# A change to a kernel

A Trainium2 kernel in raw Bass. Each change is traced through the code before it is run; then its result is given, and at the end why.

## The inputs

From the reference program:

~~~python
D_MODEL = 1024
BATCH = 1
SEQ = 128
DEPTH = 1
DEC_BATCH = 1
DEC_SEQ = 1024
PAST_LEN = 128
GRID_W = 64
MLA_HEADS = 8
QK_NOPE = 64
QK_ROPE = 32
V_DIM = 64
Q_LORA = 384
KV_LORA = 256
ROPE_BASE = 10000.0
Q_BLOCK = 128
HG_HEADS = 4
HG_DK = 128
HG_DV = 128
HG_WIDTH = HG_HEADS * HG_DV
HG_CHUNK = 16
D_FF = 2816
CONV_W = 3
EPS = 1e-6
IN_SPLITS = [Q_LORA, KV_LORA, QK_ROPE,
             HG_HEADS * HG_DK,
             HG_HEADS * HG_DK,
             HG_HEADS * HG_DK,
             HG_WIDTH,
             HG_WIDTH,
             D_MODEL,
             D_MODEL]
D_IN = sum(IN_SPLITS)
kernel_name = 'mla_hgrn2_convglu_prefix_diffusion_step'
_drawn_inputs = setup_inputs
def setup_inputs(seed: int = 0) -> dict:
    key = jax.random.key(seed)
    ks = iter(jax.random.split(key, 40))
    def nrm(shape, scale):
        return jax.random.normal(next(ks), shape, jnp.float32) * scale
    def gain(shape):
        return 1.0 + nrm(shape, 0.02)
    D = D_MODEL
    return {
        'x_prompt': nrm((BATCH, SEQ, D), 1.0),
        'x_sample': nrm((DEC_BATCH, DEC_SEQ, D), 1.0),
        'cache_ckv': nrm((DEC_BATCH, DEPTH, PAST_LEN, KV_LORA), 1.0),
        'cache_krope': nrm((DEC_BATCH, DEPTH, PAST_LEN, QK_ROPE), 1.0),
        'state_hgrn_fwd': nrm((DEC_BATCH, DEPTH, HG_HEADS, HG_DK, HG_DV), 0.3),
        'state_hgrn_bwd': nrm((DEC_BATCH, DEPTH, HG_HEADS, HG_DK, HG_DV), 0.3),
        'c': nrm((DEC_BATCH, D), 1.0),
        'c_ctx': nrm((D,), 1.0),
        'w_mod': nrm((DEPTH, D, 6 * D), D ** -0.5),
        'b_mod': nrm((DEPTH, 6 * D), 0.01),
        'g_mix': gain((DEPTH, D)),
        'w_in': nrm((DEPTH, D, D_IN), D ** -0.5),
        'g_q': gain((DEPTH, Q_LORA)),
        'w_uq': nrm((DEPTH, Q_LORA, MLA_HEADS * (QK_NOPE + QK_ROPE)), Q_LORA ** -0.5),
        'g_kv': gain((DEPTH, KV_LORA)),
        'w_ukv': nrm((DEPTH, KV_LORA, MLA_HEADS * (QK_NOPE + V_DIM)), KV_LORA ** -0.5),
        'w_mla_o': nrm((DEPTH, MLA_HEADS * V_DIM, D), (MLA_HEADS * V_DIM) ** -0.5),
        'lb_param': nrm((DEPTH + 1, 2, HG_HEADS * HG_DK), 0.5),
        'g_hg': gain((DEPTH, HG_WIDTH)),
        'w_hg_o': nrm((DEPTH, HG_WIDTH, D), HG_WIDTH ** -0.5),
        'w_out': nrm((DEPTH, D, D), D ** -0.5),
        'g_ffn': gain((DEPTH, D)),
        'w_ffn_in': nrm((DEPTH, D, 2 * D_FF), D ** -0.5),
        'conv_w': nrm((DEPTH, CONV_W, D_FF), CONV_W ** -0.5),
        'conv_b': nrm((DEPTH, D_FF), 0.01),
        'w_ffn_out': nrm((DEPTH, D_FF, D), D_FF ** -0.5),
        'g_final': gain((D,)),
    }
def setup_inputs(seed=0):
    import zlib
    import numpy as np
    out = dict(_drawn_inputs(seed))
    spreads = {}
    factors = {'cache_ckv': 8.0,
     'cache_krope': 8.0,
     'state_hgrn_fwd': 49.656,
     'state_hgrn_bwd': 49.599,
     'b_mod': 3.693,
     'g_mix': 3.286,
     'g_q': 8.0,
     'g_kv': 8.585,
     'g_hg': 8.0,
     'g_ffn': 4.082,
     'conv_b': 36.405,
     'g_final': 7.73}
    for name, (base, spread) in spreads.items():
        noise = np.random.default_rng([zlib.crc32(name.encode()), seed]).standard_normal(out[name].shape)
        drawn = base * np.exp(spread * noise) if base else spread * noise
        out[name] = jnp.asarray(drawn.astype(out[name].dtype))
    for name, factor in factors.items():
        out[name] = (out[name] * factor).astype(out[name].dtype)
    return out
~~~

## The kernel

This version passes the check below. Parts that the changes do not touch are left out, as marked.

~~~python
import numpy as np
import concourse.bass as bass
from concourse import mybir
from contextlib import ExitStack
F32 = mybir.dt.float32
F32R = mybir.dt.float32r
I32 = mybir.dt.int32
ACT = mybir.ActivationFunctionType
ALU = mybir.AluOpType
AX = mybir.AxisListType
P = 128
D = 1024
KD = D // P
TL, TC = 1024, 128
NT = TL + TC
# ... lines 16 to 62 left out
class WeightStream:
    def __init__(self, nc, arena, sems, tag):
# ... lines 65 to 69 left out
        self.hi_ready = sems("w_hi_ready")
# ... lines 71 to 77 left out
    def split_hi(self, act, s, arrived, c, free=True, size=KD * P):
# ... lines 79 to 83 left out
        act.activation(out, flat, ACT.Copy).then_inc(self.hi_ready, 1)
    def split_lo(self, pool, s, c, free=True, size=KD * P):
        pool.wait_ge(self.hi_ready, c + 1)
        flat = [t[s][:, :, :].rearrange("p k n -> p (k n)")[:, 0:size] for t in (self.lo, self.raw, self.hi)]
        pool.tensor_tensor(flat[0], flat[1], flat[2], ALU.subtract).then_inc(self.lo_ready, 1)
def gemm_chunk(pe, psum, w_hi, w_lo, x_hi, x_lo, kts, before=None):
    last = None
# ... lines 91 to 100 left out
class Norm:
    def __init__(self, arena, sems, tag, cst, kts, width, rb=None):
        self.cst, self.kts, self.width = cst, kts, width
# ... lines 104 to 130 left out
    def act_std(self, act, psum):
        act.wait_ge(self.sums_ready, 1)
        act.activation(self.stat[:, 0:TILES], psum[:, 0:TILES], ACT.Sqrt, scale=1.0 / self.width,
# ... lines 134 to 147 left out
class Apply:
    def __init__(self, arena, sems, tag, rb, rb_ready=None):
# ... lines 150 to 153 left out
        self.hi_ready = sems(f"{tag}_hi_ready")
# ... lines 155 to 169 left out
    def act(self, act, k, parts):
# ... lines 171 to 173 left out
        last.then_inc(self.hi_ready, 1)
    def pool(self, pool, k, parts):
        pool.wait_ge(self.hi_ready, k + 1)
# ... lines 177 to 409 left out
def schedule():
# ... lines 411 to 416 left out
    for h in range(HH):
# ... lines 418 to 421 left out
        for lv in range(LEVELS + 1):
            at[a + 1 + lv].append(("L", h, lv))
        for r, kind in ((9, "X"), (10, "U"), (12, "O"), (13, "S"), (14, "R")):
# ... lines 425 to 465 left out
def stage_project(nc, io, cst, base, upper, x_t, rb, h_hi, h_lo, after_x, low, up):
    with ExitStack() as ctx:
# ... lines 468 to 528 left out
        def bank(n, width=CH):
            return psum[:, n, 0:width]
# ... lines 531 to 546 left out
        with nc.Block() as block:
            @block.sync
            def _(sp):
# ... lines 550 to 568 left out
                def item(kind, h):
                    if kind == "L" and h == 0:
                        sp.wait_ge(mod_ps, MODS)
                    if kind == "L":
# ... lines 573 to 595 left out
                for s in range(SLOTS):
# ... lines 597 to 599 left out
                    for kind, h, lv in SCHEDULE[s]:
                        if kind == "mod" and h + 2 < MODS:
                            load_mod(h + 2)
                        if kind == "L" and lv != 1:
# ... lines 604 to 629 left out
            def _(pe):
# ... lines 631 to 670 left out
                def item(kind, h, lv):
# ... lines 672 to 687 left out
                    if kind == "L":
# ... lines 689 to 756 left out
                    if kind == "S":
# ... lines 758 to 800 left out
            def _(act):
# ... lines 802 to 835 left out
                def item(kind, h, lv):
# ... lines 837 to 873 left out
                    if kind == "S":
# ... lines 875 to 988 left out
            def _(dve):
# ... lines 990 to 1017 left out
                def item(kind, h, lv):
# ... lines 1019 to 1037 left out
                    if kind == "L":
# ... lines 1039 to 1087 left out
                    if kind == "S":
                        dve.wait_ge(std_ready, h + 1)
                        dve.reciprocal(ostat[:, TILES:2 * TILES], ostat[:, 0:TILES]).then_inc(rstd_ready, 1)
                    if kind == "R":
                        dve.wait_ge(gated_ready, 3 * h + 3)
                        dve.wait_ge(rb_ps, h + 1)
                        for g in range(3):
                            cols = slice(g * CH, (g + 1) * CH)
                            last = dve.tensor_tensor(gate[h % 2][:, cols], bank(rb_bank(g)), gate[h % 2][:, cols], ALU.mult)
                        last.then_inc(out_ready, 1)
                    if kind == "kv_square":
                        for k in range(2):
                            norm_kv.dve_add(dve, k)
                    if kind == "kv_sums":
                        norm_kv.dve_rstd(dve)
                    if kind == "cache":
                        dve.wait_ge(cache_t, 1)
                        dve.tensor_copy(ckv_t[:, :, :], psum[:, 3, 0:256].rearrange("p (k n) -> p k n", k=2)).then_inc(cache_copied, 1)
                        dve.tensor_copy(key[r, TL:KEY_CTX], psum[r, 3, 256:384])
                        dve.tensor_copy(out_kr[:, :], psum[:, 3, 384:384 + ROPE]).then_inc(outs, 1)
                        dve.tensor_tensor(key[r, 0:TL], pkr[96:128, 0:TL], rope[96:128, 0:TL], ALU.mult)
                        dve.tensor_tensor(key[r, KEY_CTX:NK], pkr[96:128, TL:NT], rope[96:128, TL:NT], ALU.mult)
                        dve.tensor_tensor(pkr[r, :], pkr[r, :], rope[r, :], ALU.mult).then_inc(rot_part, 1)
                        dve.wait_ge(rot_part, 1)
                        dve.tensor_tensor(key[r, 0:TL], key[r, 0:TL], pkr[r, 0:TL], ALU.add)
                        dve.tensor_tensor(key[r, KEY_CTX:NK], key[r, KEY_CTX:NK], pkr[r, TL:NT], ALU.add).then_inc(key_ready, 1)
                    if kind in ("kv_apply", "q_apply"):
                        norm, first, done, name = (norm_kv, 3, 0, "g_kv") if kind == "kv_apply" else (norm_q, 0, 2, "g_q")
                        dve.wait_ge(norm.rb_ready, 1)
                        for k in range(norm.kts):
                            y = pqkv[:, first + k, :]
                            dve.tensor_tensor(y, y, norm.rb[:, :], ALU.mult).then_inc(scaled, 1)
                            dve.wait_ge(scaled, done + k + 1)
                            dve.tensor_scalar(y, y, cst.a(name, k), None, ALU.mult).then_inc(y_ready, 1)
                    if kind == "key":
                        dve.wait_ge(key_hi, 1)
                        for b in range(2):
                            dve.tensor_tensor(low.k_lo[b][r, :], key[r, :], low.k_hi[b][r, :], ALU.subtract)
                    if kind == "ckv_out":
                        dve.wait_ge(ckv_out_t, 1)
                        dve.tensor_copy(out_ckv[:, :], psum[:, 3, 0:256]).then_inc(outs, 1)
                    if kind == "q_square":
                        for k in range(3):
                            norm_q.dve_add(dve, k)
                    if kind == "q_sums":
                        norm_q.dve_rstd(dve)
                for k in range(KD):
                    app.dve(dve, k, x_t[:, k, :], [(a, b, cst.gain_mix[:, k, g:g + 1], cst.mod[:, k, g:g + 1])
                                                   for g, (a, b) in enumerate(GROUPS)])
                dve.tensor_tensor(sel[:, 0:2], cst.ident[:, 0:2], cst.ident[:, 32:34], ALU.add)
                dve.tensor_tensor(sel[:, 2:4], cst.ident[:, 64:66], cst.ident[:, 96:98], ALU.add).then_inc(sel_step, 1)
                dve.wait_ge(sel_step, 1)
                dve.tensor_tensor(sel[:, 0:2], sel[:, 0:2], sel[:, 2:4], ALU.add).then_inc(sel_step, 1)
                for s in range(SLOTS):
                    evict(s)
                    for kind, h, lv in SCHEDULE[s]:
                        if kind == "mod_t" and h == MODS - 1:
                            dve.wait_ge(modt_ps, MODS)
                            dve.tensor_tensor(cst.mod[:, 2 * KD:6 * KD, :], psum[:, 5, 0:8 * MODS].rearrange("p (j g) -> p j g", g=2),
                                              cst.cols_a[:, 2 * KD:6 * KD].unsqueeze(2).to_broadcast([P, 4 * KD, 2]),
                                              ALU.add).then_inc(mod_ready, 1)
                            dve.wait_ge(mod_ready, 1)
                            make_gain(dve, cst, cst.gain_ffn, 4 * KD, "g_ffn", gain_done)
                        item(kind, h, lv)
def stage_b_units():
    units = [("k", 0, u) for u in range(3)] + [("v", t, 0) for t in range(10)]
    units += [("k", 1, u) for u in range(3)]
    for h in range(HEADS):
        units += [("q", h, u) for u in range(3)]
        if h in (2, 4):
            units += [("k", h // 2 + 1, u) for u in range(3)]
    return units
B_UNITS = stage_b_units()
B_AT = {unit: n for n, unit in enumerate(B_UNITS)}
TOP_UNITS = tuple(("M", u) for u in range(16)) + (("P", 0), ("P", 1), ("C", 0), ("T", 0))
FIRST_TOPS = {}
for _n in range(len(TOP_UNITS)):
    FIRST_TOPS.setdefault(B_UNITS[B_AT["q", 2, 0] + 4 + (_n // 2 if _n < 12 else _n - 6)], []).append(_n)
HEAD_ITEMS = (
    ("L", 0), ("H", 0), ("S", 2), ("L", 1), ("V", 0), ("M", 0), ("M", 1),
    ("S", 3), ("L", 2), ("M", 2), ("M", 3), ("V", 1), ("M", 4), ("M", 5),
    ("S", 4), ("L", 3), ("M", 6), ("M", 7), ("V", 2), ("M", 8), ("M", 9),
    ("S", 5), ("L", 4), ("M", 10), ("M", 11), ("V", 3), ("M", 12), ("M", 13),
# ... lines 1171 to 1178 stand in the diff
UQ_PARTS = (slice(0, 2), slice(2, HEADS))
class HeadTops:
    def __init__(self, sems, low, cst, q_hi, tops, maxima, mx_hi, mx_lo, banks, order):
        self.low, self.cst, self.banks = low, cst, banks
        self.q_hi, self.tops, self.maxima, self.mx_hi, self.mx_lo = q_hi, tops, maxima, mx_hi, mx_lo
        self.order = order
        self.at = {item: n for n, item in enumerate(order)}
        self.full, self.taken = sems("tops_full"), sems("tops_taken")
        self.max_step, self.mx_hi_ready, self.mx_lo_ready = sems("max_step"), sems("mx_hi_ready"), sems("mx_lo_ready")
    def pe(self, pe, h, kind, u):
        n = self.at[h, kind, u]
        if n >= 2:
            pe.wait_ge(self.taken, n - 1)
        ps, low, q = self.banks[n % 2], self.low, self.q_hi[h % 2]
        k = low.k_hi[h % 2]
        if kind == "M":
            t, j = divmod(u, 2)
            last = pe.matmul(ps[:, :], q[0:QH, t * P:(t + 1) * P], k[0:QH, j * 512:(j + 1) * 512], start=True, stop=True)
        if kind == "P":
            for x in range(4):
                t = 4 * u + x
                last = pe.matmul(ps[:, x * P:(x + 1) * P], q[0:QH, t * P:(t + 1) * P], k[0:QH, TL:KEY_CTX], start=True, stop=True)
        if kind == "C":
            last = pe.matmul(ps[:, 0:TC], q[0:QH, TL:NT], k[0:QH, KEY_CTX:NK], start=True, stop=True)
        if kind == "T":
            pe.wait_ge(self.max_step, 2 * h + 2)
            last = pe.transpose(ps[0:TILES, 0:P], self.maxima[:, :], self.cst.ident[:, :])
        last.then_inc(self.full, 1)
    def dve(self, dve, h, kind, u):
        n = self.at[h, kind, u]
        dve.wait_ge(self.full, n + 1)
        ps = self.banks[n % 2]
        if kind == "M":
            t, j = divmod(u, 2)
            dve.tensor_reduce(self.tops[:, t, j:j + 1], ps[:, :], axis=AX.X, op=ALU.max).then_inc(self.taken, 1)
        if kind == "P":
            dve.tensor_reduce(self.tops[:, 4 * u:4 * u + 4, 2:3], ps[:, :].rearrange("p (t n) -> p t n", n=P), axis=AX.X,
                              op=ALU.max).then_inc(self.taken, 1)
        if kind == "C":
            dve.wait_ge(self.taken, n)
            if h > 0:
                dve.wait_ge(self.full, self.at[h - 1, "T", 0] + 1)
            dve.tensor_reduce(self.maxima[:, 0:8], self.tops[:, :, :], axis=AX.X, op=ALU.max).then_inc(self.max_step, 1)
            dve.tensor_reduce(self.maxima[:, 8:9], ps[:, 0:TC], axis=AX.X, op=ALU.max).then_inc(self.max_step, 1)
            dve.wait_ge(self.max_step, 2 * h + 2)
            dve.sem_inc(self.taken, 1)
        if kind == "T":
            dve.wait_ge(self.mx_hi_ready, h + 1)
            dve.scalar_tensor_tensor(self.mx_lo[0:TILES, :], ps[0:TILES, 0:P], -1.0, self.mx_hi[0:TILES, :],
                                     ALU.mult, ALU.subtract).then_inc(self.mx_lo_ready, 1)
            dve.wait_ge(self.mx_lo_ready, h + 1)
            dve.sem_inc(self.taken, 1)
    def act(self, act, h, loaded):
        n = self.at[h, "T", 0]
        act.wait_ge(self.full, n + 1)
        if h > 0:
            act.wait_ge(loaded, 32 * h)
        act.activation(self.mx_hi[0:TILES, :], self.banks[n % 2][0:TILES, 0:P], ACT.Copy, scale=-1.0).then_inc(self.mx_hi_ready, 1)
class UpWeights:
    def __init__(self, nc, offset):
        arena = Arena(nc, offset)
        self.raw = arena("ukv_raw", [P, 2, D])
        self.k_hi, self.k_lo = arena("uk_hi", [P, 2, 512], F32R), arena("uk_lo", [P, 2, 512], F32R)
        self.v_hi, self.v_lo = arena("uv_hi", [P, 2, 512], F32R), arena("uv_lo", [P, 2, 512], F32R)
        self.end = arena.at
    def part(self, x):
        return self.raw[:, :, :].rearrange("p k (h n) -> p (k h) n", n=P)[:, :, 64 * x:64 * x + 64]
    def split_hi(self, act):
        act.activation(self.k_hi[:, :, :].rearrange("p k (h n) -> p (k h) n", n=64), self.part(0), ACT.Copy)
        return act.activation(self.v_hi[:, :, :].rearrange("p k (h n) -> p (k h) n", n=64), self.part(1), ACT.Copy)
    def split_lo(self, pool):
        for x, hi, lo in ((0, self.k_hi, self.k_lo), (1, self.v_hi, self.v_lo)):
            hi, lo = [t[:, :, :].rearrange("p k (h n) -> p (k h) n", n=64) for t in (hi, lo)]
            last = pool.tensor_tensor(lo, self.part(x), hi, ALU.subtract)
        return last
def stage_attention(nc, io, cst, lower, more, low, up):
    with ExitStack() as ctx:
        sems = Signals(nc, ctx, "s4")
        vst_hi = [more(f"vst_hi{i}", [P, 512], F32R) for i in range(3)]
        vst_lo = [more(f"vst_lo{i}", [P, 512], F32R) for i in range(3)]
# ... lines 1259 to 1268 left out
        prob = [lower(f"prob{i}", [P, TL]) for i in range(2)]
        p_hi = [lower(f"p_hi{i}", [P, TL], F32R) for i in range(P_RING)]
        p_lo = [lower(f"p_lo{i}", [P, TL], F32R) for i in range(P_RING)]
# ... lines 1272 to 1277 left out
        ps_s = [ctx.enter_context(nc.psum_tensor(f"ps_s{i}", [P, 2, 512], F32)) for i in range(2)]
        ps_m = [ctx.enter_context(nc.psum_tensor(f"ps_m{i}", [P, 512], F32)) for i in range(2)]
        ps_o = ctx.enter_context(nc.psum_tensor("ps_o", [P, 2, 512], F32))
        ps_oc = ps_s[1][:, 1, 0:TC]
# ... lines 1282 to 1291 left out
        s_full, exp_done, hi_ready = sems("s_full"), sems("exp_done"), sems("hi_ready")
# ... lines 1293 to 1300 left out
        def ring(n):
            x = n % B_RING
            return (*ps_s, ps_o)[x // 2][:, x % 2, :]
# ... lines 1304 to 1307 left out
        def walk(unit, item):
            for kind, x, u in B_UNITS:
# ... lines 1310 to 1312 left out
                if (kind, x, u) == ("q", 0, 2):
                    item("Dk", 0, 0)
                    item("Dq", 0, 0)
                    item("Dv", 0, 0)
# ... lines 1317 to 1319 left out
                if (kind, x, u) == ("q", 3, 2):
                    item("Dk", 0, 1)
# ... lines 1322 to 1324 left out
            item("S", 0, 0)
            item("S", 1, 0)
            item("Dv", 0, 1)
            for h in range(HEADS):
                for kind, u in HEAD_ITEMS:
# ... lines 1330 to 1335 left out
                    elif kind == "S" and u >= 10:
                        if h < HEADS - 1:
                            item("S", u - 10, h + 1)
                    else:
                        item(kind, u, h)
        with nc.Block() as block:
            @block.sync
            def _(sp):
# ... lines 1344 to 1383 left out
                def item(kind, u, h):
                    e = h % 2
                    if kind == "Dk":
# ... lines 1387 to 1389 left out
                    if kind == "Dv":
# ... lines 1391 to 1393 left out
                    if kind == "T":
                        rows = [io["mx"][2 * h + i:2 * h + i + 1, :] for i in range(2)]
                        for ready, row, src in ((top.mx_hi_ready, rows[0], mx_hi), (top.mx_lo_ready, rows[1], mx_lo)):
                            sp.wait_ge(ready, h + 1)
                            sp.dma_start(row.rearrange("o (t n) -> (o t) n", n=P), src[0:TILES, :].bitcast(F32)).then_inc(mx_stored, 16)
                        sp.wait_ge(mx_stored, 32 * (h + 1))
                        for dst, row in zip((q_hi, q_lo), rows):
                            sp.dma_start(dst[e][96:97, :].bitcast(F32), row).then_inc(mx_loaded, 16)
                def store(h):
                    sp.wait_ge(o_read, 2 * h + 2)
                    sp.dma_start(io["o_mla"][h * P:(h + 1) * P, :], o_raw[h % 2][:, :]).then_inc(o_stored[h % 2], 16)
                walk(unit, item)
                store(HEADS - 2)
                store(HEADS - 1)
                for i in range(2):
                    sp.wait_ge(o_stored[i], 16 * HEADS // 2)
            @block.tensor
            def _(pe):
                def unit(kind, x, u):
                    n = B_AT[kind, x, u]
                    a, z = cut(kind, u)
                    ps = ring(n)[:, 0:z - a]
                    if n >= B_RING:
                        pe.wait_ge(u_act, n - B_RING + 1)
                        pe.wait_ge(u_dve, n - B_RING + 1)
                    if kind == "k":
                        cols = slice(x * P, (x + 1) * P)
                        pairs = [(w[:, k, cols], c[:, k, a:z]) for k in range(2)
                                 for w, c in ((up.k_hi, low.c_hi), (up.k_hi, low.c_lo), (up.k_lo, low.c_hi))]
                    if kind == "v":
                        rows = slice(x * P, (x + 1) * P)
                        pairs = [(c[:, k, rows], w[:, k, :]) for k in range(2)
                                 for c, w in ((low.c_hi, up.v_hi), (low.c_lo, up.v_hi), (low.c_hi, up.v_lo))]
                    if kind == "q":
                        if u == 0 and x in (0, 2):
                            pe.wait_ge(uq_ready, x // 2 + 1)
                        cols = slice(x * P, (x + 1) * P)
                        pairs = [(w[:, k, cols], q[:, k, a:z]) for k in range(3)
                                 for w, q in ((uq_hi, low.qn_hi), (uq_hi, low.qn_lo), (uq_lo, low.qn_hi))]
                    for m, (w, c) in enumerate(pairs):
                        last = pe.matmul(ps, w, c, start=(m == 0), stop=(m == len(pairs) - 1))
                    last.then_inc(u_full, 1)
                def item(kind, u, h):
                    e = h % 2
                    if kind in "MPCT":
                        if (kind, u) == ("M", 0):
                            pe.wait_ge(q_hi_ready, h + 1)
                            pe.wait_ge(k_loaded[e], 32 * (h // 2 + 1))
                        top.pe(pe, h, kind, u)
                    if kind == "S":
                        if 10 * h + u >= 2:
                            pe.wait_ge(exp_done, 10 * h + u - 1)
                        if h == 0 and u < 2:
                            pe.wait_ge(u_act, len(B_UNITS))
                            pe.wait_ge(u_dve, len(B_UNITS))
                            pe.wait_ge(fixed_set, 1)
                        if u == 1 and h > 0:
                            pe.wait_ge(o_read, 2 * h)
                        if u == 0:
                            pe.wait_ge(q_lo_ready, h + 1)
                            pe.wait_ge(mx_loaded, 32 * h + 32)
                        parts = ((low.k_hi, q_hi), (low.k_hi, q_lo), (low.k_lo, q_hi))
                        if u == 9:
                            for m, (a, x) in enumerate(parts):
                                last = pe.matmul(ps_s[1][:, 0, 0:TC], a[e][0:QH + 1, KEY_CTX:NK], x[e][0:QH + 1, TL:NT],
                                                 start=(m == 0), stop=(m == 2))
                        else:
                            for j in range(2):
                                for m, (a, x) in enumerate(parts):
                                    last = pe.matmul(ps_s[u % 2][:, j, :], a[e][0:QH + 1, u * P:(u + 1) * P],
                                                     x[e][0:QH + 1, j * 512:(j + 1) * 512], start=(m == 0), stop=(m == 2))
                        last.then_inc(s_full, 1)
                    if kind == "V":
                        pe.wait_ge(*lo_of(h, u))
                        if u == 0:
                            pe.wait_ge(v_loaded[e], 32 * (h // 2 + 1))
                            if h < 2:
                                pe.wait_ge(fixed_v, h + 1)
                            if h > 0:
                                pe.wait_ge(o_read, 2 * h - 1)
                        parts = ((v_hi, p_hi), (v_hi, p_lo), (v_lo, p_hi))
                        for m, (a, x) in enumerate(parts):
                            if u == 9:
                                last = pe.matmul(ps_oc, a[e][:, 9, :], x[9 % P_RING][:, 0:TC], start=(m == 0), stop=(m == 2))
                            else:
                                for j in range(2):
                                    last = pe.matmul(ps_o[:, j, :], a[e][:, u, :], x[u % P_RING][:, j * 512:(j + 1) * 512],
                                                     start=(u == 0 and m == 0), stop=(u == 8 and m == 2))
                        if u >= 8:
                            last.then_inc(o_full, 1)
                walk(unit, item)
            @block.scalar
            def _(act):
                def split_uq_hi(part):
                    heads = UQ_PARTS[part]
                    raw = uq_raw[:, :, :].rearrange("p k (h n) -> p k h n", n=QH)[:, :, heads, :]
                    hi = uq_hi[:, :, :].rearrange("p k (h n) -> p k h n", n=P)[:, :, heads, :]
                    for k in range(3):
                        act.activation(hi[:, k, :, 96:112], raw[:, k, :, 80:96], ACT.Copy, scale=-1.0)
                        act.activation(hi[:, k, :, 112:128], raw[:, k, :, 64:80], ACT.Copy)
                        last = act.activation(hi[:, k, :, 0:96], raw[:, k, :, :], ACT.Copy)
                    last.then_inc(uq_hi_ready, 1)
                def split_uq_rot(part):
                    lo = uq_lo[:, :, :].rearrange("p k (h n) -> p k h n", n=P)[:, :, UQ_PARTS[part], :]
                    act.wait_ge(uq_lo_ready, part + 1)
                    for k in range(3):
                        act.activation(lo[:, k, :, 96:112], lo[:, k, :, 80:96], ACT.Copy, scale=-1.0)
                        last = act.activation(lo[:, k, :, 112:128], lo[:, k, :, 64:80], ACT.Copy)
                    last.then_inc(uq_ready, 1)
                def unit(kind, x, u):
                    n = B_AT[kind, x, u]
                    a, z = cut(kind, u)
                    if n == 4:
                        act.wait_ge(uq_loaded, 16)
                        split_uq_hi(0)
                    if n == 6:
                        split_uq_rot(0)
                        split_uq_hi(1)
                    if n == 13:
                        split_uq_rot(1)
                    act.wait_ge(u_full, n + 1)
                    if kind == "k":
                        if x > 0 and u == 0:
                            act.wait_ge(k_stored, 32 * x)
                        act.activation(kst_hi[:, a:z], ring(n)[:, 0:z - a], ACT.Copy).then_inc(u_act, 1)
                    if kind == "v":
                        if x >= 3:
                            act.wait_ge(v_stored[x % 3], 32 * (x // 3))
                        act.activation(vst_hi[x % 3][:, :], ring(n), ACT.Copy).then_inc(u_act, 1)
                    if kind == "q":
                        if x >= 2 and u == 0:
                            act.wait_ge(q_stored[x % 2], 16 * (x // 2))
                        act.activation(qst[x % 2][0:64, a:z], ring(n)[0:64, 0:z - a], ACT.Copy).then_inc(u_act, 1)
                def item(kind, u, h):
                    e = h % 2
                    if kind == "F":
                        ones = cst.ones[96:97, :].unsqueeze(1).to_broadcast([1, NK // P, P])
                        for x in range(2):
                            row_hi, row_lo = [k[x][96:97, :].rearrange("p (t n) -> p t n", n=P) for k in (low.k_hi, low.k_lo)]
                            act.activation(row_hi, ones, ACT.Copy)
                            last = act.activation(row_lo, ones, ACT.Copy, scale=0.0)
                        last.then_inc(fixed_set, 1)
                        fix_v(0)
                    if kind == "H":
                        act.wait_ge(qf_loaded, 16 * (h + 1))
                        if h >= 2:
                            act.wait_ge(s_full, 10 * (h - 1))
                        act.activation(q_hi[e][0:QH, :], qf[0:QH, :], ACT.Copy).then_inc(q_hi_ready, 1)
                    if kind == "T":
                        top.act(act, h, mx_loaded)
                    if kind == "S":
                        if (h, u) == (0, 0):
                            act.wait_ge(q_roped, 3 * HEADS)
                            act.wait_ge(k_stored, 32 * HEADS // 2)
                        if (h, u) == (0, 4):
                            for i in range(2):
                                act.wait_ge(q_stored[i], 16 * HEADS // 2)
                            fix_v(1)
                        width = TC if u == 9 else TL
                        act.wait_ge(s_full, 10 * h + u + 1)
                        if 10 * h + u >= 2:
                            act.wait_ge(*(lo_of(h, u - 2) if u >= 2 else lo_of(h - 1, u + 8)))
                        src = ps_s[u % 2][:, :, :].rearrange("p j c -> p (j c)")[:, 0:width]
                        act.activation(prob[u % 2][:, 0:width], src, ACT.Exp, scale=SCALE).then_inc(exp_done, 1)
                        act.wait_ge(exp_done, 10 * h + u + 1)
                        act.activation(p_hi[u % P_RING][:, 0:width], prob[u % 2][:, 0:width], ACT.Copy).then_inc(hi_ready, 1)
                    if kind == "V" and u >= 8:
                        act.wait_ge(o_full, 2 * h + u - 7)
                        if u == 8:
                            if h >= 2:
                                act.wait_ge(o_stored[h % 2], 16 * (h // 2))
                            act.activation(o_raw[h % 2][:, 0:TL].rearrange("p (j c) -> p j c", j=2), ps_o[:, :, :],
                                           ACT.Copy).then_inc(o_read, 1)
                        else:
                            act.activation(o_raw[h % 2][:, TL:NT], ps_oc, ACT.Copy).then_inc(o_read, 1)
                def fix_v(x):
                    ones = cst.ones[:, 0:64].unsqueeze(1).to_broadcast([P, 10, 64])
                    act.activation(v_hi[x][:, :, 0:64], ones, ACT.Copy)
                    act.activation(v_lo[x][:, :, 0:64], ones, ACT.Copy, scale=0.0).then_inc(fixed_v, 1)
                walk(unit, item)
            @block.vector
            def _(dve):
                r = slice(64, 96)
                def unit(kind, x, u):
                    n = B_AT[kind, x, u]
                    a, z = cut(kind, u)
                    if kind in "kv":
                        dve.wait_ge(u_act, n + 1)
                    if kind == "k":
                        if x > 0 and u == 0:
                            dve.wait_ge(k_stored, 32 * x)
                        dve.tensor_tensor(kst_lo[:, a:z], ring(n)[:, 0:z - a], kst_hi[:, a:z], ALU.subtract).then_inc(u_dve, 1)
                    if kind == "v":
                        if x >= 3:
                            dve.wait_ge(v_stored[x % 3], 32 * (x // 3))
                        dve.tensor_tensor(vst_lo[x % 3][:, :], ring(n), vst_hi[x % 3][:, :], ALU.subtract).then_inc(u_dve, 1)
                    if kind == "q":
                        dve.wait_ge(u_full, n + 1)
                        if x >= 2 and u == 0:
                            dve.wait_ge(q_stored[x % 2], 16 * (x // 2))
                        if x >= 1:
                            dve.wait_ge(q_roped, 3 * (x - 1) + u + 1)
                        dve.tensor_tensor(qst[x % 2][r, a:z], ring(n)[r, 0:z - a], low.rope[r, a:z], ALU.mult).then_inc(rope_part, 1)
                        dve.tensor_tensor(part[r, a:z], ring(n)[96:128, 0:z - a], low.rope[96:128, a:z], ALU.mult).then_inc(u_dve, 1)
                def item(kind, u, h):
                    if kind in "MPCT":
                        top.dve(dve, h, kind, u)
                    if kind == "L" and u not in POOL_LO:
                        width = TC if u == 9 else TL
                        dve.wait_ge(hi_ready, 10 * h + u + 1)
                        dve.tensor_tensor(p_lo[u % P_RING][:, 0:width], prob[u % 2][:, 0:width], p_hi[u % P_RING][:, 0:width],
                                          ALU.subtract).then_inc(lo_dve, 1)
                walk(unit, item)
            @block.gpsimd
            def _(pool):
                r = slice(64, 96)
                def split_uq_lo(part):
                    heads = UQ_PARTS[part]
                    raw = uq_raw[:, :, :].rearrange("p k (h n) -> p k h n", n=QH)[:, :, heads, :]
                    hi, lo = [t[:, :, :].rearrange("p k (h n) -> p k h n", n=P)[:, :, heads, 0:QH] for t in (uq_hi, uq_lo)]
                    pool.wait_ge(uq_hi_ready, part + 1)
                    for k in range(3):
                        last = pool.tensor_tensor(lo[:, k, :, :], raw[:, k, :, :], hi[:, k, :, :], ALU.subtract)
                    last.then_inc(uq_lo_ready, 1)
                def unit(kind, x, u):
                    n = B_AT[kind, x, u]
                    a, z = cut(kind, u)
                    if kind == "q":
                        pool.wait_ge(rope_part, 3 * x + u + 1)
                        pool.wait_ge(u_dve, n + 1)
                        if (x, u) == (2, 0):
                            pool.wait_ge(q_lo_ready, 1)
                        pool.tensor_tensor(qst[x % 2][r, a:z], qst[x % 2][r, a:z], part[r, a:z], ALU.add).then_inc(q_roped, 1)
                def item(kind, u, h):
                    e = h % 2
                    if kind == "G":
                        pool.wait_ge(q_hi_ready, h + 1)
                        if h == 0:
                            pool.wait_ge(q_roped, 6)
                        pool.tensor_tensor(q_lo[e][0:QH, :], qf[0:QH, :], q_hi[e][0:QH, :], ALU.subtract).then_inc(q_lo_ready, 1)
                    if kind == "L" and u in POOL_LO:
                        pool.wait_ge(hi_ready, 10 * h + u + 1)
                        pool.tensor_tensor(p_lo[u % P_RING][:, :], prob[u % 2][:, :], p_hi[u % P_RING][:, :],
                                           ALU.subtract).then_inc(lo_pool, 1)
                split_uq_lo(0)
                split_uq_lo(1)
                walk(unit, item)
def stage_merge(nc, io, cst, arena, m_hi, m_lo, partial):
    with ExitStack() as ctx:
        sems = Signals(nc, ctx, "s6")
        KB = KD // 2
        x_hi = [arena(f"{x}_hi", [P, KB, NT], F32R) for x in ("hg", "mla")]
        x_lo = [arena(f"{x}_lo", [P, KB, NT], F32R) for x in ("hg", "mla")]
        w_raw = [arena(f"s6_w_raw{s}", [P, KB, P]) for s in range(2)]
        w_hi = [arena(f"s6_w_hi{s}", [P, KB, P], F32R) for s in range(2)]
        w_lo = [arena(f"s6_w_lo{s}", [P, KB, P], F32R) for s in range(2)]
        rows = [arena(f"o_rows{i}", [P, NT]) for i in range(2)]
        den = [arena(f"o_den{i}", [P, NT]) for i in range(2)]
        gates = [arena(f"merge_gates{i}", [P, NT]) for i in range(2)]
        y = [arena(f"merge_y{i}", [P, NT]) for i in range(2)]
        psum = [ctx.enter_context(nc.psum_tensor(f"s6_psum{i}", [P, 4, 512], F32)) for i in range(2)]
        w_loaded, w_hi_ready, w_lo_ready = [sems(f"w_loaded{s}") for s in range(2)], sems("w_hi_ready"), sems("w_lo_ready")
        x_loaded, x_hi_ready, x_lo_ready = [sems(f"x_loaded{i}") for i in range(2)], sems("x_hi_ready"), sems("x_lo_ready")
        den_loaded, logs, inverse, quotient = [sems(f"den_loaded{i}") for i in range(2)], sems("logs"), sems("inverse"), sems("quotient")
        g_loaded, bank_ps = [sems(f"g_loaded{i}") for i in range(2)], sems("bank_product")
        gated, y_ready, hi_ready, lo_ready = sems("gated"), sems("y_ready"), sems("hi_ready"), sems("lo_ready")
        weights = [io[name].rearrange("(k p) n -> p k n", p=P) for name in ("w_hg_o", "w_mla_o")]
        CHUNKS_M = 2 * KD
        with nc.Block() as block:
            @block.sync
            def _(sp):
                def load_w(c):
                    half, n = divmod(c, KD)
                    if c >= 2:
                        sp.wait_ge(w_lo_ready, c - 1)
                    sp.dma_start(w_raw[c % 2][:, :, :], weights[half][:, :, n * P:(n + 1) * P]).then_inc(w_loaded[c % 2], 16)
                def load_gate(c):
                    half, n = divmod(c, KD)
                    if c >= 2:
                        sp.wait_ge(gated, 3 * (c - 1))
                    at = (n + (KD if half == 0 else 0)) * P
                    sp.dma_start(gates[c % 2][:, :], io["gates"][at:at + P, :]).then_inc(g_loaded[c % 2], 16)
                def load_x(k):
                    if k >= 2:
                        sp.wait_ge(x_lo_ready, k - 1)
                    if k < KB:
                        sp.dma_start(rows[k % 2][:, :], io["o_hg"][k * P:(k + 1) * P, :]).then_inc(x_loaded[k % 2], 16)
                        return
                    for half in range(2):
                        at = (2 * (k - KB) + half) * P
                        to = slice(half * VD, (half + 1) * VD)
                        sp.dma_start(den[k % 2][to, :], io["o_mla"][at:at + VD, :]).then_inc(den_loaded[k % 2], 16)
                        sp.dma_start(rows[k % 2][to, :], io["o_mla"][at + VD:at + P, :]).then_inc(x_loaded[k % 2], 16)
                load_w(0)
                load_x(0)
                load_x(1)
                load_w(1)
                load_gate(0)
                load_x(2)
                load_x(3)
                load_gate(1)
                for c in range(2, CHUNKS_M):
                    load_w(c)
                    if KB <= c + 2 < KD:
                        load_x(c + 2)
                    load_gate(c)
            @block.scalar
            def _(act):
                def split_w(c):
                    act.wait_ge(w_loaded[c % 2], 16 * (c // 2 + 1))
                    if c >= 2:
                        act.wait_ge(bank_ps, 3 * (c - 1))
                    act.activation(w_hi[c % 2][:, :, :], w_raw[c % 2][:, :, :], ACT.Copy).then_inc(w_hi_ready, 1)
                def split_x(k):
                    half, n = divmod(k, KB)
                    if half == 0:
                        act.wait_ge(x_loaded[k % 2], 16 * (k // 2 + 1))
                    else:
                        act.wait_ge(quotient, n + 1)
                    act.activation(x_hi[half][:, n, :], rows[k % 2][:, :], ACT.Copy).then_inc(x_hi_ready, 1)
                def invert(n):
                    act.wait_ge(den_loaded[n % 2], 32 * (n // 2 + 1))
                    act.activation(den[n % 2][:, :], den[n % 2][:, :], ACT.Ln).then_inc(logs, 1)
                    act.wait_ge(logs, n + 1)
                    act.activation(den[n % 2][:, :], den[n % 2][:, :], ACT.Exp, scale=-1.0).then_inc(inverse, 1)
                def split_y(n):
                    act.wait_ge(y_ready, n + 1)
                    act.activation(m_hi[:, n, :], y[n % 2][:, :], ACT.Copy).then_inc(hi_ready, 1)
# ... lines 1722 to 1736 left out
            def _(pool):
# ... lines 1738 to 1741 left out
                def split_y(n):
                    pool.wait_ge(hi_ready, n + 1)
# ... lines 1744 to 1813 left out
def flat_pieces(j):
    if j < 2:
        return [(LAT0 + j * CH, j * CH, CH)]
    return [(LAT0 + 2 * CH, 2 * CH, TL - 2 * CH), (CTX0, TL, TC)]
# ... lines 1818 to 1823 left out
def stage_out_ffn(nc, io, cst, base, m_hi, m_lo, h_hi, h_lo):
    with ExitStack() as ctx:
# ... lines 1826 to 1889 left out
        with nc.Block() as block:
# ... lines 1891 to 1958 left out
            def _(act):
# ... lines 1960 to 1987 left out
                def u_split(g, x):
                    act.wait_ge(v_taken, 6 * g + 3 * x + 3)
                    dst = u_hi[:, x, :] if g < LAST else (u0_hi, u1_hi)[x][:, :]
                    for at, src, n in ((LAT0, 0, TL), (CTX0, TL, TC)):
# ... lines 1992 to 2048 left out
            def _(pool):
# ... lines 2050 to 2053 left out
                def u_split(g, x):
# ... lines 2055 to 2057 left out
                    for at, src, n in ((LAT0, 0, TL), (CTX0, TL, TC)):
# ... lines 2059 to 2385 left out
OUTPUTS = [("y_prompt", (1, TC, D)), ("y_sample", (1, TL, D)), ("new_ckv", (1, 1, TC, KVL)),
           ("new_krope", (1, 1, TC, ROPE)), ("new_state_fwd", (1, 1, HH, DK, DK)),
# ... lines 2388 to 2426 left out
~~~

## The check

Each version is built for the chip and then run in the instruction-level simulator with its race detector on. The run must end, and the outputs must be finite and agree with the reference within bounds. A version can fail by a data race, a semaphore race, a deadlock, NaN or inf, wrong values, a read of memory that it has not written, or a refusal by the build. The simulator fills memory that was never written with NaN and refuses most reads of bytes that still belong to an earlier tile.

## Change 1, to the kernel above

~~~diff
--- before.py
+++ after.py
@@ -1171,8 +1171,8 @@
     ("S", 6), ("L", 5), ("G", 0), ("Dq", 0), ("M", 14), ("M", 15), ("V", 4), ("P", 0), ("P", 1),
     ("S", 7), ("L", 6), ("C", 0), ("V", 5),
     ("S", 8), ("L", 7), ("T", 0), ("V", 6),
-    ("S", 9), ("Dk", 0), ("L", 8), ("V", 7), ("L", 9), ("V", 8), ("V", 9), ("Dv", 0),
-    ("S", 10), ("S", 11))
+    ("S", 9), ("Dk", 0), ("L", 8), ("V", 7), ("S", 10), ("L", 9), ("V", 8), ("V", 9), ("Dv", 0),
+    ("S", 11))
 POOL_LO = (1, 2, 3, 4, 5)
 P_RING = 4
 B_RING = 6
~~~

### Trace

1. The single hunk reorders HEAD_ITEMS. `("S", 10)`, which `walk` turns into `item("S", 0, h + 1)`, moves from after `("Dv", 0)` to between `("V", 7)` and `("L", 9)`. It touches `ps_s[0]`, `prob[0]`, `p_hi[0]` and the semaphores `s_full`, `exp_done`, `hi_ready`, `lo_dve`, `mx_loaded`, `q_lo_ready` and `o_read`. It adds no buffer or operand. `("S", 11)` stays last.

2. Counts. The S items keep their order 8, 9, 10, 11, so `s_full`, `exp_done` and `hi_ready` still reach 10h+u+1 at item (h, u). L and V items keep their order among themselves, so `lo_dve`, `o_full` and `o_read` count as before. For h = 7, `if h < HEADS - 1` drops the item wherever it stands.

3. PE waits for S(0, h+1), taking h = 0. `pe.wait_ge(exp_done, 10 * h + u - 1)` needs 9, the Exp of S8, earlier in ACT's stream. `q_lo_ready` ≥ 2 comes from G, and `mx_loaded` ≥ 64 from SP's T item; both stand before `("S", 9)`. The treatment of G and T (lines 1330 to 1335) is left out. On SP the T DMAs precede Dk, so Dk's waits cannot hold them. With h = 6 the values are 69, 8 and 256, met by the same items. PE does not stall on V8 or V9.

4. ACT waits for S(0, h+1). `s_full` ≥ 10h+11 comes from step 3. `lo_of(h - 1, u + 8)` is L8 of head h, on DVE because 8 is not in POOL_LO. L8 waits for `hi_ready` ≥ 10h+9 from S8 and stands before the moved item. The body of `lo_of` is left out. Can a cycle form through L9 or V8? L9 waits for `hi_ready` ≥ 10h+10 from S9, which ACT issues before S10. PE's V8 waits for L8 and V9 for L9. ACT's V8 and V9 copies wait on `o_full`, raised by those matmuls. Every wait points backwards in the list.

5. `ps_s[0]`. S10 has u = 0 and writes both banks of `ps_s[0]`. The last reader is the Exp of S8, covered by `exp_done` ≥ 10h+9. Do V8 and V9, now after S10, share those banks? V8 writes `ps_o` and V9 writes `ps_oc = ps_s[1][:, 1, 0:TC]`. S9 uses `ps_s[1][:, 0, 0:TC]`. All are other banks. The accumulation into `ps_o` from V0 to V8 keeps its written-bits, since `start=True` on S10 clears only banks of `ps_s[0]`. V9's overwrite of `ps_oc` follows the Exp of S7 through L9.

6. `prob[0]`. The Exp of S10 overwrites it. Its readers from S8 are ACT's Copy and DVE's L8. The wait on L8 closes the second, and L8 itself waited for `hi_ready` from that Copy. L9 reads `prob[1]`, which S10 leaves alone.

7. `p_hi` ring, P_RING = 4. The slots by u are 4→0, 5→1, 6→2, 7→3, 8→0, 9→1. The moved item runs with u = 0 of the next head, so `act.activation(p_hi[u % P_RING][:, 0:width], prob[u % 2][:, 0:width], ACT.Copy)` writes `p_hi[0][:, 0:1024]`. S8 wrote the same slot. V8 reads it through `x[u % P_RING][:, j * 512:(j + 1) * 512]` in the parts `(v_hi, p_hi)` and `(v_lo, p_hi)`. Ten items a head on a ring of four make slot 0 return after two items, not four.

8. What orders that Copy against V8? ACT waits for `s_full` ≥ 10h+11, L8 and its own `exp_done`. In the old order PE issued V8 and V9 before S10. The Trainium skill, "PSUM — Partial Sum Buffer", states that matmuls start and complete in program order, so `s_full` implied that V8 had finished reading. ACT had also waited on `o_full` for its V8 copy before reaching S10. In the new order V8 follows S10 on PE, and ACT's `o_full` wait follows its S10 item. Neither guard remains. V8 waits only for `lo_of(h, 8)`, which precedes the Copy, so nothing places V8 after the write either. With h = 0, PE raises `s_full` to 11 and starts the six V8 matmuls while ACT runs the Exp and then rewrites `p_hi[0]`. The write and the read are unordered for h = 0 to 6.

9. Remaining places. `p_lo[0]` is next written by L0 of head h+1, which waits for `hi_ready` ≥ 10h+11 only. DVE may pass L9 and reach it while V8 still reads `p_lo[0]`, a second unordered pair. `p_hi[1]` is rewritten by S11, after ACT's V9 copy and `o_read` ≥ 2(h+1), so it stays ordered.

10. Weighing. The build has nothing new to refuse, and steps 2 to 4 show no deadlock or ambiguous count. The missing order on `p_hi[0]` holds on every schedule and is met at the end of head 0, whichever access lands first. V8 may finish before the Copy and leave values right, so wrong values rank below. The forecast is a data race between ACT's Copy into `p_hi[0]` and the V8 matmuls.

Verdict before the run: it fails with a data race (chance of passing: 4 in 100).

### Result

The version failed with a data race.

~~~text
RaceCondition: Single-core race (core 0)
WRITE(p_hi0_7706) without proper synchronization with prior op READ(p_hi0_7706) which is PE instruction #4450, but this WRITE is only synchronized with PE instructions through #4445.
Prior Instruction I-8640 :  PE Matmult out=[dt.float32@ps_o_set:[[1024, 128], [1, 512]]] in=[dt.float32r@p_hi0_7706_set:[[1024, 128], [1, 512]], dt.float32r@v_lo0_7695_set+1024:[[1280, 128], [1, 128]]] start_tensor_calc=False stop_tensor_calc=True tile_size=(128, 128) tile_position=(0, 0) 
Current Instruction I-10121 : ACT Activation wait:S[s4_exp_done]>=11 out=[dt.float32r@p_hi0_7706_set:[[1024, 128], [1, 1024]]] in=[dt.float32@prob0_7704_set:[[1024, 128], [1, 1024]], 0, 1, 0] func=ActivationFunctionType.Copy  update:S[s4_hi_ready]++1
~~~

## Trying a fix

Steps 7 and 8 found this: the Copy rewriting `p_hi0` (I-10121) lacks order against V8's `v_lo0` matmul, PE #4450, being synchronized only through #4445. The Copy must wait for V8's `o_full`; step 9's `p_lo[0]` pair then closes through `hi_ready`, and the hoist stays.

~~~diff
--- before.py
+++ after.py
@@ -1556,4 +1556,6 @@
                         src = ps_s[u % 2][:, :, :].rearrange("p j c -> p (j c)")[:, 0:width]
                         act.activation(prob[u % 2][:, 0:width], src, ACT.Exp, scale=SCALE).then_inc(exp_done, 1)
+                        if u == 0 and h > 0:
+                            act.wait_ge(o_full, 2 * h - 1)
                         act.wait_ge(exp_done, 10 * h + u + 1)
                         act.activation(p_hi[u % P_RING][:, 0:width], prob[u % 2][:, 0:width], ACT.Copy).then_inc(hi_ready, 1)
~~~

Head h-1's V8 raises `o_full` to 2h-1 on its last matmul, so the Copy follows every read of `p_hi[0]`, and L0 follows through `hi_ready`. PE's V8 needs only L8, issued before S10's Copy, so no cycle forms. V9's later increment comes from PE in order after V8's. The remaining risk is a left-out wait in Dk, Dq or Dv that relied on the old order, which seems small. Chance of passing: 91 in 100.

The patched version passed the check.

The patch cures the fault: it restores the lost order before the write, and the same wait orders L0's write of `p_lo[0]` through `hi_ready`. The run shows no race, deadlock or wrong value; the version was not run on a chip. The forecast's risk in Dk, Dq and Dv rested on left-out lines. Given up is any overlap of S10's Copy with V8; its matmuls and Exp stay early. By the printed waits, placing `("S", 10)` between V8 and V9 should also keep the order (not run).

## Why change 1 failed

The rule comes from the code: a ring slot may be rewritten only once every read of its old contents is ordered before the write; for a reader on another engine that takes a wait that covers it. Before the change V8 stood ahead of S10 in the list, so two waits protected the slot: PE's order carried by `s_full`, and ACT's own `o_full` wait.

The Trainium skill, "Trainium Architecture — The Big Picture", says engines synchronize only through semaphores. On a chip a late V8 could therefore read head 1's probabilities (not run).

The trace in hindsight. Steps 7 and 8 decided it, and both hold. Step 9 found the second pair. Step 1 wrongly lists `o_read` for the moved item: in the printed S branches only `if u == 1 and h > 0` waits on it, which is S11. The verdict does not rest on that.

Step 3 rested on the left-out handling of G and T in `walk`, and step 4 on the left-out body of `lo_of`. The first run settles that the build accepted the kernel and that no deadlock came before the race. The patched version, with the same item order, ran to the end. The `p_lo[0]` race of step 9 follows from the code, but the first run stopped at `p_hi[0]`, and the one added wait closes both pairs, so no run showed that race alone.

To carry over. When an item is moved earlier past other items, list the ring slots that it and the items waiting on it write, and check that every reader of each slot's old contents is still ordered before the write, by a wait that covers it or an explicit drain. Look hardest where the index restarts each head and the items per head (10) are not a multiple of the ring size (4).
